# A change to a kernel

A Trainium2 kernel in Tile. Each change is traced through the code before it is run; then its result is given, and at the end why.

## The inputs

From the reference program:

~~~python
D_MODEL = 1024
BATCH = 1
SEQ = 256
DEPTH = 2
MIX_A = D_MODEL // 2
RET_HEADS = 4
RET_HEAD_DIM = (D_MODEL - MIX_A) // RET_HEADS
RET_WIDTH = RET_HEADS * RET_HEAD_DIM
IN_COLS = 2 * MIX_A + 4 * RET_WIDTH
CONV_WIDTH = 31
RET_CHUNK = 128
ROPE_BASE = 10000.0
S5_GROUP = 16
S5_GROUPS = D_MODEL // S5_GROUP
S5_STATE = 64
D_FF = 4 * D_MODEL
N_EVEN = (DEPTH + 1) // 2
N_ODD = DEPTH // 2
EPS = 1e-6
N_A_LAYERS = DEPTH // 2
N_B_LAYERS = DEPTH - N_A_LAYERS
SSM_EXPAND = 2
D_INNER = SSM_EXPAND * D_MODEL
SSM_HEAD_DIM = 64
SSM_HEADS = D_INNER // SSM_HEAD_DIM
SSM_GROUPS = 4
SSM_HPG = SSM_HEADS // SSM_GROUPS
D_STATE = 128
CONV_WIDTH_2 = 4
CONV_CH = D_INNER + 2 * SSM_GROUPS * D_STATE
SSM_IN = D_INNER + CONV_CH + SSM_HEADS
CHUNK = 128
ATT_HEADS = 16
KV_HEADS = 4
HEAD_DIM = 64
Q_PER_KV = ATT_HEADS // KV_HEADS
ATT_WIDTH = ATT_HEADS * HEAD_DIM
KV_WIDTH = KV_HEADS * HEAD_DIM
WINDOW = 128
BLOCK = WINDOW
ROPE_THETA = 10000.0
PLE_DIM = 256
def setup_inputs(seed=0):
    out = dict(first_inputs(seed))
    for name, value in second_inputs(seed + 1).items():
        if name != "x":
            out[name + "_2"] = value
    return out
def setup_inputs(seed=0):
    import zlib
    import numpy as np
    out = dict(_drawn_inputs(seed))
    spreads = {}
    factors = {'conv_b': 8.0,
     'cln_g': 5.84,
     'cln_b': 8.0,
     's5_lam_re': 64.0,
     'ssm_conv_b_2': 2.882,
     'kv_norm_w_2': 7.831,
     'k_norm_w_2': 8.0,
     'attn_norm_w_2': 8.0,
     'q_norm_w_2': 8.0,
     'attn_sinks_2': 64.0,
     'ple_norm_w_2': 8.0}
    for name, (base, spread) in spreads.items():
        noise = np.random.default_rng([zlib.crc32(name.encode()), seed]).standard_normal(out[name].shape)
        drawn = base * np.exp(spread * noise) if base else spread * noise
        out[name] = jnp.asarray(drawn.astype(out[name].dtype))
    for name, factor in factors.items():
        out[name] = (out[name] * factor).astype(out[name].dtype)
    return out
~~~

## The kernel

This version passes the check below. Parts that the changes do not touch are left out, as marked.

~~~python
import math
from contextlib import ExitStack, contextmanager, nullcontext
import numpy as np
import concourse.bass as bass
from concourse import mybir
F32 = mybir.dt.float32
F32R = mybir.dt.float32r
I32 = mybir.dt.int32
AF = mybir.ActivationFunctionType
ALU = mybir.AluOpType
ADD, SUB, MUL, MAX, MIN, POW = ALU.add, ALU.subtract, ALU.mult, ALU.max, ALU.min, ALU.pow
AX = mybir.AxisListType
P = 128
D = 1024
EPS = 1e-6
NEG = -1.0e30
COL = {}
_n = 0
for _name, _w in (("c", 8), ("conv_w", 124), ("conv_b", 4), ("ssm_conv_w", 96), ("ssm_conv_b", 24),
                  ("s5_d", 8), ("lam_re", 64), ("lam_im", 64), ("log_step", 64), ("norm_g", 32), ("ssm_norm", 8),
                  ("kv_norm", 8), ("attn_norm", 8), ("ple_norm", 16), ("cln_g", 4), ("cln_b", 4), ("ssm_gnorm", 16)):
    COL[_name] = (_n, _n + _w)
    _n += _w
NCOL = _n
CON = {}
_n = 0
for _name, _w in (("ident", 128), ("tri", 128), ("invf", 32), ("eye16", 16), ("negssd", 128), ("neg0", 128),
                  ("neg1", 256), ("rot", 256)):
    CON[_name] = (_n, _n + _w)
    _n += _w
    if _name == "eye16":
# ... lines 32 to 43 stand in the diff
TA = 0
TB = 1
TC = 2
TD = 0
TE = 1
TF = 1
TG = 1
CB = 20
CC = 12
CD = 12
CE = 14
G1 = 2
G2 = 3
K1 = 1
K3 = 1
K6 = 1
K2 = 0
K4 = 1
K5 = 0
E1 = 0
E2 = 0
E3 = 0
UG = 4
GM = 1
LEAD = 8
TK = 3
XA = 2
XB = 7
NPRE = 0
NP2 = 2
NP3 = 2
WS = 2
PIE = [[1, 1, ()], [4, 8, ()], [4, 4, ()], [4, 8, ()], [4, 8, (2, 6)], [1, 1, ()], [1, 1, ()], [1, 1, ()]]
PSS = 0
T2 = 0
T3 = 0
T4 = 0
T0 = 0
NW = 7
def _constants():
    c = np.zeros((P, NCON), np.float32)
    def put(name, a):
        lo, hi = CON[name]
        c[:, lo:hi] = np.asarray(a, np.float32).reshape(P, hi - lo)
    i = np.arange(P)
    put("ident", np.eye(P))
    put("tri", (i[:, None] <= i[None, :]))
    put("negssd", np.where(i[:, None] <= i[None, :], 0.0, NEG))
    put("neg0", np.where(i[None, :] <= i[:, None], 0.0, NEG))
    j = np.arange(256) - P
    put("neg1", np.where((j[None, :] <= i[:, None]) & (i[:, None] - j[None, :] < 128), 0.0, NEG))
    inv = np.float32(10000.0) ** (-np.arange(0, 128, 2, dtype=np.float32) / np.float32(128))
    ang = (np.arange(256, dtype=np.float32)[:, None] * inv.astype(np.float32)[None, :]).astype(np.float64)
    rot = np.concatenate([np.cos(ang), np.sin(ang)], 1).reshape(2, P, 128).transpose(1, 0, 2)
    put("rot", rot)
    invf = np.float32(10000.0) ** (-(np.arange(32, dtype=np.float32) * np.float32(2.0) / np.float32(64)))
    put("invf", np.broadcast_to(invf, (P, 32)))
    put("eye16", (i[:, None] % 16) == np.arange(16)[None, :])
    g = 1.0 - 2.0 ** (-5.0 - np.arange(4))
    n = np.arange(-P, 256)
    dec = g[None, :, None] ** np.abs(i[:, None, None] - n[None, None, :]) * (128.0 ** -0.5)
    dec = dec.reshape(P, 4 * 384).astype(np.float32)
    return c, dec
def _units(w):
    k, n = w.shape
    return np.ascontiguousarray(
        w.reshape(k // 512, 4, P, n // 512, 512).transpose(3, 0, 2, 1, 4).reshape(n // 512, k // 512, P, 2048))
ALL = ("mix0", "mlp0", "mix1", "mlp1", "normf", "ssd", "ple0", "attn", "ple1")
def tile_body(ctx, tc, A, out, phases=ALL):
    nc = tc.nc
    V, S, G, T = nc.vector, nc.scalar, nc.gpsimd, nc.tensor
    PSUM = bass.MemoryType.PSUM
    cst = ctx.enter_context(tc.tile_pool(name="cst", bufs=1))
# ... lines 117 to 120 left out
    dr = ctx.enter_context(tc.tile_pool(name="dr", bufs=1, space=bass.MemoryType.DRAM))
# ... lines 122 to 141 left out
    fill = []
    gen = []
    def tick(n=1, todo=fill):
# ... lines 145 to 150 left out
    def drain(todo=fill):
# ... lines 152 to 157 left out
    S.dma_start(cols[:, :8], A["cols"][:, :8])
    x = [cst.tile([P, D], F32, name=f"x{t}") for t in range(2)]
    identr = cst.tile([P, P], F32R, name="identr")
    def load_con():
        nc.sync.dma_start(cols[:, 8:], A["cols"][:, 8:])
        nc.sync.dma_start(con, A["con"][:, :NRES])
        S.copy(identr, con[:, :P])
    def load_x():
        for t in range(2):
            nc.sync.dma_start(x[t], A["x"][t * P:(t + 1) * P, :])
# ... lines 168 to 174 left out
    def con_late(name, pool):
        lo, hi = CON[name]
        t_ = pool.tile([P, hi - lo], F32, name=nm(name))
        S.dma_start(t_, A["con"][:, lo:hi])
# ... lines 179 to 181 left out
    G.memset(ones, 1.0)
    half = cst.tile([P, 64], F32, name="half")
    G.memset(half, -0.5)
    halfpi = cst.tile([P, 1], F32, name="halfpi")
    G.memset(halfpi, math.pi / 2)
    def row(src, pool=None):
        r = (pools["row"].tile([P, D], F32, tag="row", name=nm("row"), bufs=1) if pool is None else
             pool.tile([P, D], F32, name=nm("row")))
        if src is not None:
            w = src.shape[-1]
            G.dma_start(r[:, :w], src.partition_broadcast(P))
# ... lines 193 to 195 left out
    def split(s, w=2048):
# ... lines 197 to 199 left out
        for i in range(max(na, nv)):
# ... lines 201 to 203 left out
            if i < nv:
                a, b = i * w // nv, (i + 1) * w // nv
                (G if lo_pool and lo_pool.pop(0) or i in slow else V).tensor_tensor(out=l[:, a:b], in0=s[:, a:b], in1=h[:, a:b].bitcast(F32), op=SUB)
# ... lines 207 to 216 left out
    def behind(*todo):
        with ExitStack() as es:
            for i in todo:
                es.enter_context(tc.issue_after(i))
            yield
    def unit(ap, w=None):
        with behind(*(gates.pop(0) if gates else ())):
# ... lines 224 to 261 left out
    def linear(W, xh, xl, nlist, consume, kgs=None, hook=None, late=None, w=None, ks=None, tag="a",
# ... lines 263 to 266 left out
        while i < len(nlist):
# ... lines 268 to 280 left out
            for n, t, kk in order:
# ... lines 282 to 284 left out
                for kg, k in kk:
                    wh, wl = us[n, kg]
                    kt = kg * 4 + k
                    mm3(ps, xh[:, kt, t * P:(t + 1) * P], xl[:, kt, t * P:(t + 1) * P], wh[:, k], wl[:, k],
                        (kg, k) == ks[0], (kg, k) == ks[-1])
                flush()
                if kk[-1] == ks[-1]:
                    after = consume(t, n, ps)
                    if after:
                        held.append(after)
# ... lines 295 to 299 left out
    def to_T(srcs, xh, xl, kt0, t, scale=1.0, w=None):
# ... lines 301 to 315 left out
        return S.mul(h, pv, scale).ins, V.scalar_tensor_tensor(l, pv, scale, h.bitcast(F32), op0=MUL, op1=SUB).ins
    junk = cst.tile([P, 512], mybir.dt.bfloat16, name="junk")
    def rstd_of(t, half_of=False, keep=None):
# ... lines 319 to 325 left out
        G.tensor_tensor(out=r, in0=v, in1=half[:, :1], op=POW)
        return r
    def new_T(hp, nk=8, tag="xT", bufs=1):
        xh = hp.tile([P, nk, 256], F32R, tag=tag + "h", name=nm(tag + "h"), bufs=bufs)
        xl = hp.tile([P, nk, 256], F32R, tag=tag + "l", name=nm(tag + "l"), bufs=bufs)
        return xh, xl
    def norm_a(t, hf, r, tag="t"):
        xr = scaled(t, hf, r)
        return turn(xr, tag)
    def scaled(t, hf, r):
        xr = tmp("xr")
        S.activation(xr, x[t][:, hf * 512:(hf + 1) * 512], AF.Identity, scale=r)
        return xr
    def turn(xr, tag="t"):
        ps = bank(tag)
        for k in range(4):
            T.transpose(ps[:, k * P:(k + 1) * P], xr[:, k * P:(k + 1) * P], ident)
        return ps
    def norm_b(t, hf, ps, w, shift, xh, xl):
        h = tmp("hT").rearrange("p (k n) -> p k n", k=4)
        for i in range(4):
            k = hf * 4 + i
            S.activation(h[:, i], ps[:, i * P:(i + 1) * P], AF.Identity, scale=w[:, k:k + 1], bias=shift[:, k:k + 1])
        hi = xh[:, hf * 4:hf * 4 + 4, t * P:(t + 1) * P]
        return (S.copy(hi, h).ins,
                V.tensor_tensor(xl[:, hf * 4:hf * 4 + 4, t * P:(t + 1) * P], h, hi.bitcast(F32), op=SUB).ins)
    def raw_T(t, src, xh, xl, w):
        for hf in range(2):
            to_T([src[:, hf * 512 + i * P:hf * 512 + (i + 1) * P] for i in range(4)], xh, xl, hf * 4, t,
                 w=None if w is None else w[:, hf * 4:hf * 4 + 4])
    def prep_raw(pool, half_of, keep, tag="xT", w=None):
        def go():
            prepared["xT"] = new_T(pool, tag=tag)
            norm_raw(0, half_of, keep, prepared["xT"], w)
        return go
    def norm_raw(t, half_of, keep, xT, w=None):
        rstd_of(t, half_of, keep)
        held.append(lambda: raw_T(t, x[t], *xT, w))
    def exp_(o, z, sc):
        ln2 = math.log(2.0)
        hi = 0.693359375
        w = z.shape[-1]
        y, k, r, pl, ik = (sc[:, i * w:(i + 1) * w] for i in range(5))
        magic = 12582912.0
        V.tensor_scalar(y, z, -87.0, 88.0, op0=MAX, op1=MIN)
        V.tensor_scalar(k, y, 1.0 / ln2, magic, op0=MUL, op1=ADD)
        V.tensor_scalar(k, k, magic, None, op0=SUB)
        V.scalar_tensor_tensor(r, k, -hi, y, op0=MUL, op1=ADD)
        V.scalar_tensor_tensor(r, k, hi - ln2, r, op0=MUL, op1=ADD)
        V.tensor_scalar(ik.bitcast(I32), k, 127.0, 8388608.0, op0=ADD, op1=MUL)
        V.tensor_scalar(pl, r, 1.0 / 5040.0, None, op0=MUL)
        for n in (720.0, 120.0, 24.0, 6.0, 2.0, 1.0):
            V.scalar_tensor_tensor(pl, pl, 1.0 / n, r, op0=ADD, op1=MUL)
        V.scalar_tensor_tensor(o, pl, 1.0, ik, op0=ADD, op1=MUL)
    cact = cst.tile([P, 8], F32, name="cact")
    cth = small(8, "cth")
    S.activation(cth, colp("c"), AF.Tanh, scale=0.5)
    V.scalar_tensor_tensor(cth, cth, 1.0, colp("c"), op0=ADD, op1=MUL)
    act_done = V.tensor_scalar(cact, cth, 0.5, None, op0=MUL)
    mod = {}
    def ada(layer, b, scan=False):
        ps = bank("t" if scan and b == 2 else "f")
        rs = pools["row"].tile([P, 512], F32, tag="rs", name=nm("rs"), bufs=1)
        (G if scan else V).memset(rs, 0.0)
        G.dma_start(rs[0:P:32], A["ada_b"][layer].rearrange("(b j n) -> b j n", b=3, j=4)[b])
        for kt in range(8):
            if layer + b == 0 and kt % 3 or scan and kt % WS:
                s = wp.tile([P, 2048], F32, tag="wh", name=nm("st"))
            elif "sa" in pools:
# ... lines 395 to 408 stand in the diff
                last = T.matmul(ps[32 * j:32 * j + 32, :], cact[:, kt:kt + 1].to_broadcast([P, 32]),
                                s[:, j * 512:(j + 1) * 512], start=(kt == 0), stop=(kt == 7))
            mod["last"] = last.ins
            yield
        if (layer, b) in PA:
            for j in range(4):
                T.matmul(ps[32 * j:32 * j + 32, :], ones[:, :1].to_broadcast([P, 32]),
                         sums[:, j * 512:(j + 1) * 512], start=True, stop=True)
        if scan:
            bias, rs = rs, tmp("rz")
            S.copy(rs, ps)
            G.tensor_tensor(out=rs, in0=rs, in1=bias, op=ADD)
        else:
            V.tensor_tensor(rs, ps, rs, op=ADD)
        names = (("shift", "scale"), ("gate", "shift2"), ("scale2", "gate2"))[b]
        if b:
            d = dr.tile([4, 512], F32, name=nm("modd"))
            G.dma_start(d, rs[0:P:32, :])
            for q in range(2):
                if "gate" in names[q]:
                    mod[layer, names[q]] = d[2 * q:2 * q + 2, :].rearrange("a n -> (a n)")
        p2 = bank("f")
        for i in range(4):
            T.transpose(p2[:, i * P:(i + 1) * P], rs[:, i * P:(i + 1) * P], ident)
        pv = p2.rearrange("p (i a j e) -> p a j i e", i=4, a=2, j=2)
        for q in range(2):
            if "gate" in names[q]:
                continue
            m = cst.tile([P, 2, 4], F32, name=nm("modc"))
            mod[layer, names[q]] = mc = m.rearrange("p j i -> p (j i)")
            if "shift" in names[q]:
                (S.copy if scan else V.tensor_copy)(m, pv[:, q, :, :, 0])
            elif scan:
                a = layer * 16 + (8 if b else 0)
                S.activation(m, pv[:, q, :, :, 0], AF.Identity, bias=1.0)
                G.tensor_tensor(out=mc, in0=mc, in1=colp("norm_g")[:, a:a + 8], op=MUL)
            else:
                a = layer * 16 + (8 if b else 0)
                mod["modc"] = V.scalar_tensor_tensor(m, pv[:, q, :, :, 0], 1.0,
                                       colp("norm_g")[:, a:a + 8].rearrange("p (j i) -> p j i", j=2),
                                       op0=ADD, op1=MUL).ins
    def add_gated(t, n, ps, gate):
        sl = slice(n * 512, (n + 1) * 512)
        w = tmp("gt")
        V.tensor_tensor(w, ps, gate[:, sl], op=MUL)
        mod["x"] = V.tensor_tensor(x[t][:, sl], x[t][:, sl], w, op=ADD).ins
    def early():
        if "mix1" in phases:
            s5_tables()
        if "attn" in phases:
            pos_tables()
    def mix0():
        with tc.tile_pool(name="m0", bufs=1, reuse_waits="tile") as hp:
            xh, xl = new_T(pp)
            pss = {}
            first = ada(0, 0)
            for kt in range(8):
                if kt == XA:
                    load_con()
                if kt == XB:
                    load_x()
                next(first)
            for t in range(2):
                r = rstd_of(t)
                for hf in range(2):
                    pss[t, hf] = norm_a(t, hf, r, "rv"[t])
            tick(1, [first])
            def norm(t):
                for hf in range(2):
                    done = norm_b(t, hf, pss[t, hf], mod[0, "scale"], mod[0, "shift"], xh, xl)
# ... lines 479 to 482 left out
            with behind(mod["modc"]):
                tick(E2, gen)
            done = norm(0)
            with behind(*done):
                tick(E3, gen)
            gates.extend([()] * UG + [done[:1]] * (4 - UG))
            pools["sa"] = pools["sums"] = hp
# ... lines 490 to 498 left out
            def c_a(t, n, ps):
# ... lines 500 to 506 left out
                def after():
# ... lines 508 to 510 left out
                    S.mul(apad[:, :, 15 + t * P:15 + (t + 1) * P], p2.rearrange("p (c n) -> p c n", c=4), 0.5)
# ... lines 512 to 552 left out
            def retained(t):
# ... lines 554 to 564 left out
                G.tensor_tensor(out=rr, in0=ss, in1=half[:, :4], op=POW)
# ... lines 566 to 581 left out
            def conv():
                for c in (0, 2):
# ... lines 584 to 593 left out
                    outs.extend(o)
            taps, outs = [conv()], []
            W = A["w_in"]
            linear(W, xh, xl, [0, 1], c_a, late=lambda: norm(1), hook=lambda t, n: tick(TA), tag=("r", "a"))
            lo_pool.extend(LO)
# ... lines 599 to 602 left out
            nc.sync.dma_start(dec, A["dec"].rearrange("p (h a n) -> p h a n", h=4, a=3))
# ... lines 604 to 610 left out
            gate = row(mod[0, "gate"])
            wo = {}
            for kg in (1, 0):
                for n in range(2):
                    wo[n, kg] = unit(A["w_out"][n, kg])
# ... lines 616 to 633 left out
            def normed(t):
# ... lines 635 to 644 left out
                G.tensor_tensor(out=r, in0=v, in1=half[:, :1], op=POW)
# ... lines 646 to 648 left out
            def gained(t, y):
# ... lines 650 to 660 left out
                S.mul(h, z.rearrange("p (c n) -> p c n", c=4), 0.5)
# ... lines 662 to 695 left out
    def norm_mlp(layer, t, xT):
        r = rstd_of(t)
        xrs = [scaled(t, hf, r) for hf in range(2)]
        def pe():
            pss = [turn(xr, tag) for xr, tag in zip(xrs, "tf")]
            for hf in range(2):
                norm_b(t, hf, pss[hf], mod[layer, "scale2"], mod[layer, "shift2"], *xT)
        held.append(pe)
    def mlp(layer):
        with tc.tile_pool(name=f"mlp{layer}", bufs=1, reuse_waits="tile") as hp, psum(f"mlp{layer}", acc=4):
            pools["sums"] = hp
# ... lines 707 to 711 left out
            gate = row(mod[layer, "gate2"])
            if layer == 1:
                mod["wf"] = row(A["norm_f"], hp)
            mod["gate"] = [mod["x"]] if GM else []
            W1, W2 = A["w_fc1"][layer], A["w_fc2"][layer]
            acc = {}
            nstep = [0]
            def step():
                if layer == 0:
                    nstep[0] += 1
                    if nstep[0] % G1 == 0:
                        with behind(*mod["gate"]):
# ... lines 724 to 727 left out
            def fc1(g):
# ... lines 729 to 738 left out
                for n in (2 * g, 2 * g + 1):
                    us = [unit(W1[n, kg]) for kg in range(2)]
                    for c0 in (0, 2):
                        ps = pa()
                        for j in range(2):
                            sl = slice((c0 + j) * P, (c0 + j + 1) * P)
                            for kt in range(8):
                                wh, wl = (u_[:, kt % 4, sl] for u_ in us[kt // 4])
                                o = ps[:, j * 256:(j + 1) * 256]
                                T.matmul(o, wh, xh[:, kt], start=kt == 0, stop=False)
                                T.matmul(o, wh, xl[:, kt], start=False, stop=False)
                                T.matmul(o, wl, xh[:, kt], start=False, stop=kt == 7)
# ... lines 751 to 759 left out
            def fc2(g):
                hh, hl = hid.pop(g)
                us = {(n, kg): unit(W2[n, 2 * g + kg]) for kg in range(2) for n in range(2)}
                for n, t, kgs in ([(n, t, (0, 1)) for t in range(2) for n in range(2)] if g == 3 else
# ... lines 764 to 766 left out
                    for kg in kgs:
                        wh, wl = us[n, kg]
                        for k in range(4):
                            kt = kg * 4 + k
                            mm3(acc[t, n], hh[:, kt, t * P:(t + 1) * P], hl[:, kt, t * P:(t + 1) * P],
                                wh[:, k], wl[:, k], g == 0 and kt == 0, g == 3 and kt == 7)
# ... lines 773 to 796 left out
        V.tensor_scalar(k, k, magic, None, op0=SUB)
# ... lines 798 to 803 left out
        S.activation(cs, k, AF.Sin, scale=-1.0, bias=halfpi)
        return sn, cs
    def s5_tables():
# ... lines 807 to 814 left out
            at[0] += w
            return sc[:, at[0] - w:at[0]]
        def tc_():
            return tl(128).rearrange("p (e c) -> p e c", e=2)
        lr, dt, z, mag, li = tl(), tl(), tl(), tl(), colp("lam_im")
        es = tl(320)
        exp_(dt, colp("log_step"), es)
        V.tensor_scalar(lr, colp("lam_re"), -1e-4, None, op0=MIN)
        V.tensor_tensor(z, lr, dt, op=MUL)
        exp_(mag, z, es)
        ang = tl()
        V.tensor_tensor(ang, li, dt, op=MUL)
        sn, cs = sincos(ang, 64, tl)
        t1, t2 = tl(), tl()
        free = [tl(128) for _ in range(4)] + [es[:, :128], es[:, 128:256]]
        def cmul(a, b):
            o = free.pop().rearrange("p (e c) -> p e c", e=2)
            V.tensor_tensor(t1, a[:, 0], b[:, 0], op=MUL)
            V.tensor_tensor(t2, a[:, 1], b[:, 1], op=MUL)
            V.tensor_tensor(o[:, 0], t1, t2, op=SUB)
            V.tensor_tensor(t1, a[:, 0], b[:, 1], op=MUL)
            V.tensor_tensor(t2, a[:, 1], b[:, 0], op=MUL)
            V.tensor_tensor(o[:, 1], t1, t2, op=ADD)
            return o
        a1 = tc_()
        V.tensor_tensor(a1[:, 0], mag, cs, op=MUL)
        V.tensor_tensor(a1[:, 1], mag, sn, op=MUL)
        f0, nr, den = tc_(), tl(), tl()
        V.tensor_scalar(nr, a1[:, 0], -1.0, None, op0=ADD)
        V.tensor_tensor(t1, lr, lr, op=MUL)
        V.tensor_tensor(t2, li, li, op=MUL)
        V.tensor_tensor(den, t1, t2, op=ADD)
        V.reciprocal(den, den)
        V.tensor_tensor(t1, nr, lr, op=MUL)
        V.tensor_tensor(t2, a1[:, 1], li, op=MUL)
        V.tensor_tensor(t1, t1, t2, op=ADD)
        V.tensor_tensor(f0[:, 0], t1, den, op=MUL)
        V.tensor_tensor(t1, a1[:, 1], lr, op=MUL)
        V.tensor_tensor(t2, nr, li, op=MUL)
        V.tensor_tensor(t1, t1, t2, op=SUB)
        V.tensor_tensor(f0[:, 1], t1, den, op=MUL)
        fk = [f0]
        for k in range(3):
            fk.append(cmul(fk[k], a1))
        a2 = cmul(a1, a1)
        ak = [a1, a2, cmul(a2, a1), cmul(a2, a2)]
        for d in range(2):
            sl = slice(d * 32, d * 32 + 32)
            for k in range(4):
                S.copy(pw[:, :, sl, k], fk[3 - k if d == 0 else k][:, :, sl])
                S.copy(po[:, :, sl, k], ak[k if d == 0 else 3 - k][:, :, sl])
            S.copy(a4[:, d, 0], ak[3][:, :, sl])
            S.mul(a4[:, d, 1, 0], ak[3][:, 1, sl], -1.0)
            S.copy(a4[:, d, 1, 1], ak[3][:, 0, sl])
    def s5_gen(hp):
        pw, po = s5["pw"], s5["po"]
        Ed = dr.tile([2, P, 8, 512], F32, name="Ed")
        Od = dr.tile([2, P, 8, 512], F32, name="Od")
        Kd = dr.tile([2, 16, 8, 2, 2, 112], F32, name="Kd")
        s5["Ed"], s5["Od"], s5["Kd"] = Ed, Od, Kd
        kk = [hp.tile([P, 8, 4, 16], F32, name=nm("kk")) for _ in range(2)]
        bds = []
        for z in range(2):
            bd = hp.tile([P, 2, 4, 32], F32, name=nm("bd"))
            G.memset(bd, 0.0)
            bds.append(bd)
# ... lines 881 to 887 stand in the diff
            def p4(tab, e):
                return tab[:, e, c0:c0 + 4].unsqueeze(3).to_broadcast([P, 4, 4, 16])
            et = hp.tile([P, 2, 4, 4, 16], F32, tag="et", name=nm("et"), bufs=2)
            for e in range(2):
                e2 = hp.tile([P, 4, 4, 16], F32, tag="e2", name=nm("e2"))
                V.tensor_tensor(et[:, e], p4(pw, 0), w4(bi if e else br), op=MUL)
                V.tensor_tensor(e2, p4(pw, 1), w4(br if e else bi), op=MUL)
                V.tensor_tensor(et[:, e], et[:, e], e2, op=ADD if e else SUB)
            bd = bds[q % 2]
            for g in range(2):
                ps_ = slice(64 * g, 64 * g + 64)
                S.copy(bd[ps_, :, :, g * 16:g * 16 + 16], et[ps_, :, :, 0 if d else 3])
            ps = pt()
            for e in range(2):
                for i in range(2):
                    T.transpose(ps[:, (e * 2 + i) * P:(e * 2 + i + 1) * P],
# ... lines 904 to 910 stand in the diff
                o2 = hp.tile([P, 4, 4, 16], F32, tag="e2", name=nm("o2"))
                o4 = oo[:, e, :, ls, :]
                S.mul(oo[:, e, :, l0], ci if e else cr, -1.0 if e else 1.0)
                V.tensor_tensor(o4, p4(po, 0), w4(ci if e else cr), op=MUL)
                V.tensor_tensor(o2, p4(po, 1), w4(cr if e else ci), op=MUL)
                if e == 0:
                    V.tensor_tensor(o4, o4, o2, op=SUB)
                else:
# ... lines 919 to 925 stand in the diff
                for j in range(4):
                    T.matmul(kp[32 * j:32 * j + 32, :64], bd[:, e, j, :],
                             oo[:, e, j, d:d + 4].rearrange("p l n -> p (l n)"), start=(e == 0), stop=(e == 1))
            S.copy(kk[d][:, q % 8].rearrange("p l n -> p (l n)"), kp[:, :64])
            yield
        kc = scratch(896).rearrange("p (g l n) -> p g l n", g=8, l=7)
        kf4, kb4 = kk
        S.copy(kc[:, :, 4:7].rearrange("p g l n -> p g (l n)"), kf4[:, :, 1:4].rearrange("p g l n -> p g (l n)"))
        S.copy(kc[:, :, 0:3].rearrange("p g l n -> p g (l n)"), kb4[:, :, 0:3].rearrange("p g l n -> p g (l n)"))
        V.tensor_tensor(kc[:, :, 3], conp("eye16").unsqueeze(1).to_broadcast([P, 8, 16]),
                        colp("s5_d").unsqueeze(2).to_broadcast([P, 8, 16]), op=MUL)
        V.tensor_tensor(kc[:, :, 3], kc[:, :, 3], kf4[:, :, 0], op=ADD)
        V.tensor_tensor(kc[:, :, 3], kc[:, :, 3], kb4[:, :, 3], op=ADD)
        for j in range(4):
            for g in range(2):
                p0 = 32 * j + 16 * g
                nc.sync.dma_start(Kd[j % 2, :, :, j // 2, g, :], kc[p0:p0 + 16].rearrange("p g l n -> p g (l n)"))
    def prep_mix1():
        r = rstd_of(0)
        prepared.update(xrs=[scaled(0, hf, r) for hf in range(2)])
    def mix1():
        xrs = take(prep_mix1)["xrs"]
        with tc.tile_pool(name="m1", bufs=1, reuse_waits="tile") as hp, psum("m1", ys=4):
            def big(n):
                return hp.tile([P, 4096], F32, tag="eo", name=nm(n), bufs=2)
            ready = {}
            def get(n):
                for k_ in ((0, 0), (0, 1), (1, 0), (1, 1))[len(ready):n]:
                    ready[k_] = unit(A["w_glu"][k_])
            Es = [big("E").rearrange("p (q n) -> p q n", q=8) for _ in range(2)]
            def load_E(d):
                for ib in range(2):
                    mod["E"] = nc.sync.dma_start(Es[d][:, ib * 4:ib * 4 + 4], s5["Ed"][d][:, ib * 4:ib * 4 + 4]).ins
            load_E(0)
            ud = [u_.bitcast(F32).rearrange("p k n -> p (k n)").rearrange("p (c f n) -> p c f n", c=16, f=2)
                  for u_ in new_T(pp)]
            for u_ in ud:
                for f in range(2):
                    G.memset(u_[64 * f:64 * f + 64, :, 1 - f], 0.0)
            zero = hp.tile([P, P], F32R, name="zero")
            S.mul(zero, ident, 0.0)
            pick = tmp("pick").rearrange("p (j h s n) -> p j h s n", j=4, h=2, s=4)
            iv = ident.rearrange("p (j h n) -> p j h n", j=4, h=2)
            for s_ in range(4):
                S.copy(pick[:, :, :, s_], iv)
            wu, su = (hp.tile([P, 32], F32, name=nm("wu")) for _ in range(2))
            for o, c in ((wu, mod[1, "scale"]), (su, mod[1, "shift"])):
                ps = pa()
                for j4 in range(4):
                    T.matmul(ps[:, j4 * 8:(j4 + 1) * 8], pick[:, j4].rearrange("p h s n -> p (h s n)"), c,
                             start=True, stop=True)
                S.copy(o.rearrange("p (a j) -> p j a", j=4), ps[:, :32].rearrange("p (j a) -> p j a", j=4))
            with tc.tile_pool(name="m1e", bufs=1) as h5:
                st = [h5.tile([P, 65, 64], F32, tag=f"st{d}", name=nm("st5")) for d in range(2)]
                load_E(1)
                Tm = scratch().rearrange("p (c n) -> p c n", n=64)
                for f in range(2):
                    kd = s5["Kd"][f].rearrange("c a b g w -> c (a b g) w")
                    for t in range(4):
                        p0 = 64 * f + 16 * t
                        nc.sync.dma_start(Tm[p0:p0 + 16], kd[:, :, 16 * (3 - t):16 * (3 - t) + 64])
                get(NPRE)
                rows = [bank("ys") for _ in range(4)]
                tick(T0)
                for t in range(2):
                    if t:
# ... lines 992 to 1000 left out
                for b in range(4):
# ... lines 1002 to 1012 left out
                    for f_ in range(2):
                        q0 = slice(64 * f_, 64 * f_ + 64)
                        (G if f_ else V).tensor_tensor(out=ud[b // 2][q0, (b % 2) * 8:(b % 2) * 8 + 8, f_],
# ... lines 1016 to 1059 left out
                def load_O(d, ib):
                    for e in range(2):
                        for g in range(2):
                            q0 = slice(64 * g, 64 * g + 64)
                            G.dma_start(Oz[d, ib, e][q0, g].rearrange("p (q c) n -> p q (c n)", q=4),
                                        s5["Od"][d][q0, ib * 4:ib * 4 + 4, e * 256:(e + 1) * 256])
                def clear_O(d, ib):
                    for e in range(2):
                        for g in range(2):
                            G.memset(Oz[d, ib, e][64 * g:64 * g + 64, 1 - g], 0.0)
# ... lines 1070 to 1101 left out
                with tc.issue_after(mod["last"]) if "last" in mod else nullcontext():
# ... lines 1103 to 1117 left out
                for j in range(4):
# ... lines 1119 to 1134 left out
                    for f in range(2):
                        kt = f * 4 + j
                        pv = ps.rearrange("p (s f c) -> p f c s", s=4, f=2)[:, f]
                        h = zh[:, kt, :].rearrange("p (c s) -> p c s", s=4)
                        l = zl[:, kt, :].rearrange("p (c s) -> p c s", s=4)
                        S.mul(h, pv, 0.5)
                        V.scalar_tensor_tensor(l, pv, 0.5, h.bitcast(F32), op0=MUL, op1=SUB)
                gate = row(mod[1, "gate"])
# ... lines 1143 to 1158 left out
                linear(A["w_glu"], zh, zl, [0, 1, 2, 3], c_glu, hook=lambda t, n: tick(T4), km=K2, ks=[(f, j) for j in range(4) for f in range(2)], tag="ys", ready=ready)
    def norm_twice(t):
        ys, ss = [], small(4, "ss4")
        for hf in range(2):
            sl = slice(hf * 512, (hf + 1) * 512)
            y = tmp("y")
            V.tensor_tensor(y, x[t][:, sl], mod["wf"][:, sl], op=MUL)
            S.activation(junk, y, AF.Square, scale=1.0 / 32.0, accum_out=ss[:, hf:hf + 1])
            S.activation(junk, x[t][:, sl], AF.Square, scale=1.0 / 32.0, accum_out=ss[:, 2 + hf:3 + hf])
            ys.append(y)
# ... lines 1169 to 1172 left out
        G.tensor_tensor(out=r, in0=v, in1=half[:, :2], op=POW)
        xrs = []
        for y in ys:
            xr = tmp("xr")
            S.activation(xr, y, AF.Identity, scale=r[:, 0:1])
            xrs.append(xr)
# ... lines 1179 to 1186 left out
    def norm_ssd(t, xT):
# ... lines 1188 to 1196 left out
        held.append(pe)
    def ssd():
        with tc.tile_pool(name="ssd", bufs=1, reuse_waits="tile") as hp, psum("ssd", d=2, y=2):
# ... lines 1200 to 1203 left out
            S.dma_start(nss, A["con"][:, lo:hi_])
# ... lines 1205 to 1208 left out
            S.dma_start(wdt, A["ssm_dt_w"])
            wdh, wdl = (hp.tile([P, 8, 32], F32R, name=nm("wd")) for _ in range(2))
            hrow = hp.tile([P, 3, 32], F32, name="hrow")
            S.dma_start(hrow, A["ssm_rows"].rearrange("a h -> (a h)").partition_broadcast(P))
# ... lines 1213 to 1222 left out
            linear(A["ssm_z"], xh, xl, [0], c_z)
            pv = pt()
            for kt in range(8):
                mm3(pv[:32, :256], wdh[:, kt], wdl[:, kt], xh[:, kt], xl[:, kt], kt == 0, kt == 7)
# ... lines 1227 to 1237 left out
            es = hp.tile([P, 320], F32, name="es")
            y_ = y.rearrange("p t h -> p (t h)")
            exp_(y_, y_, es)
# ... lines 1241 to 1250 left out
            exp_(ea_, hrow[:, 1], es)
            V.scalar_tensor_tensor(dta, dt, -1.0, ea_.unsqueeze(1).to_broadcast([P, 2, 32]), op0=MUL, op1=MUL)
            W = A["ssm_xbc"]
            cw = colp("ssm_conv_w").rearrange("p (b k) -> p b k", k=4)
            cb = colp("ssm_conv_b")
            def xbc(n, post):
                us = [unit(W[n, kg]) for kg in range(2)]
                for m2 in range(2):
                    ps = pa()
                    for mi in range(2):
                        m = m2 * 2 + mi
                        for kt in range(8):
                            wh, wl = us[kt // 4]
                            a_, b_ = wh[:, kt % 4, m * P:(m + 1) * P], wl[:, kt % 4, m * P:(m + 1) * P]
                            o = ps[:, mi * 256:(mi + 1) * 256]
                            T.matmul(o, a_, xh[:, kt, :], start=(kt == 0), stop=False)
                            T.matmul(o, a_, xl[:, kt, :], start=False, stop=False)
                            T.matmul(o, b_, xh[:, kt, :], start=False, stop=(kt == 7))
# ... lines 1269 to 1290 left out
            S.mul(nac, pc[:, :64].rearrange("p (t h) -> p t h", t=2), -1.0)
# ... lines 1292 to 1313 left out
            S.mul(bt.rearrange("p g n -> p (g n)"), pb, 0.5)
            cbs = {}
            def decay(g, hq):
                if hq == 0:
# ... lines 1318 to 1322 left out
                    S.mul(cbs[g], cbp[:, :256], 0.25)
                for h2 in range(2):
# ... lines 1325 to 1336 left out
                    (G if (hq * 2 + h2) in DG else V).tensor_tensor(
# ... lines 1338 to 1340 left out
            def mixed(g, t):
# ... lines 1342 to 1352 left out
                G.tensor_tensor(out=y3, in0=y3, in1=hb(hrow[:, 2]), op=MUL)
                if t == 0:
# ... lines 1355 to 1359 left out
                    S.mul(sts[g], sp, 0.5)
# ... lines 1361 to 1372 left out
                G.tensor_tensor(out=r1, in0=v1, in1=half[:, :1], op=POW)
# ... lines 1374 to 1379 left out
            for g in range(4):
                for t in range(2):
                    xs[t, g] = hp.tile([P, 512], F32, tag=f"xs{t}", name=nm("xs"), bufs=2)
                def post(m2, th, ac, g=g):
                    V.scalar_tensor_tensor(ac, th, 1.0, ac, op0=ADD, op1=MUL)
                    def after():
                        for t in range(2):
# ... lines 1387 to 1389 left out
                            S.mul(xs[t, g][:, m2 * 256:(m2 + 1) * 256], p2[:, :256], 0.5)
                    return after
                for m2, after in enumerate(xbc(g, post)):
# ... lines 1393 to 1405 left out
                    elif PO == 3:
                        if m2 == 0:
                            after()
                        else:
                            held.append(after)
                if g < 3:
                    linear(A["ssm_z"], xh, xl, [g + 1], c_z, hook=lambda t, n: mixed(n - 1, t))
# ... lines 1413 to 1415 left out
            def lin2(g0, hook=None):
                us = {(n, g): unit(A["ssm_out"][n, g]) for g in (g0, g0 + 1) for n in range(2)}
# ... lines 1418 to 1441 left out
    def ple(i):
        with tc.tile_pool(name=f"ple{i}", bufs=1, reuse_waits="tile") as hp, psum(f"ple{i}", acc=4):
            ph, pl = new_T(hp, 2, "pT")
            for t in range(2):
                pin = hp.tile([P, 256], F32, tag="pin", name=nm("pin"), bufs=2)
                S.dma_start(pin, A["p"][i, t * P:(t + 1) * P, :])
# ... lines 1448 to 1450 left out
            nc.sync.dma_start(s, A["ple_proj"][i])
# ... lines 1452 to 1474 left out
            linear(A["ple_gate_w"][i], xh, xl, [0, 1], c, km=0)
    s_at = {}
    def pos_tables():
# ... lines 1478 to 1484 left out
        S.dma_start(pi, A["positions"])
# ... lines 1486 to 1495 left out
    def attn():
        with tc.tile_pool(name="attn", bufs=1, reuse_waits="tile") as hp, psum("attn", s=2, o=2):
            sc = s_at["sc"]
            nrow = hp.tile([P, 2, 64], F32, name="nrow")
            S.dma_start(nrow, A["qk_norm"].rearrange("a h -> (a h)").partition_broadcast(P))
            sink = hp.tile([P, 16], F32, name="sink")
            S.dma_start(sink, A["sinks"].partition_broadcast(P))
# ... lines 1503 to 1507 left out
            for a in range(2):
# ... lines 1509 to 1512 left out
                tabs.append(tb)
# ... lines 1514 to 1530 left out
            def head_rstd(ps, nh, mul, eps, t):
# ... lines 1532 to 1535 left out
                V.tensor_scalar(ss, ss, mul, eps, op0=MUL, op1=ADD)
                r = small(nh, f"hr{nh}")
                G.tensor_tensor(out=r, in0=ss, in1=half[:, :nh], op=POW)
# ... lines 1539 to 1557 left out
            linear(A["kv_w"], xh, xl, [0], c_kv, w=colp("kv_norm"))
# ... lines 1559 to 1602 left out
                        V.tensor_tensor(nb[:, :npb], nb[:, :npb], sink[:, hsl], op=MAX)
                        V.tensor_scalar(nb[:, :npb], nb[:, :npb], -1.0, None, op0=MUL)
                        V.tensor_tensor(mx[:, hsl], nb[:, :npb], sink[:, hsl], op=ADD)
                        for a, h in enumerate(hb):
                            S.activation(pr[h % 8 // 2][:, h % 2, :nk], ps[:, a * nk:(a + 1) * nk], AF.Exp,
                                         scale=rq[:, t, h:h + 1], bias=nb[:, a:a + 1], accum_out=den[:, h:h + 1])
            def values(t, h8):
                pr = prs[t, h8]
                o = ops[t, h8] = bank("o")
                pT = {}
                for hq in range(2):
                    for b in range(t + 1):
                        p2 = pt()
                        for i in range(4):
                            T.transpose(p2[:, i * P:(i + 1) * P],
                                        pr[hq * 2 + i // 2][:, i % 2, b * P:(b + 1) * P], ident)
                        pT[b] = hp.tile([P, 512], F32, tag="pT", name=nm("pT"), bufs=4)
                        (V.tensor_copy if b else S.copy)(pT[b], p2)
                    for i in range(4):
                        hh = hq * 4 + i
                        kv = (h8 * 8 + hh) // 4
                        for b in range(t + 1):
                            T.matmul(o[:, hh * 64:(hh + 1) * 64], pT[b][:, i * P:(i + 1) * P],
                                     vt[b][:, kv * 64:kv * 64 + 64], start=(b == 0), stop=(b == t))
            def ended(t):
                mx, den = mxs[t], dens[t]
                S.activation(mx, mx, AF.Exp)
                V.tensor_tensor(den, den, mx, op=ADD)
                V.tensor_scalar(den, den, 2.0, None, op0=MUL)
                V.reciprocal(den, den)
                V.tensor_scalar(den, den, rs[:, t:t + 1], None, op0=MUL)
                for h8 in range(2):
                    sl = slice(h8 * 512, (h8 + 1) * 512)
                    o = tmp("o")
                    V.tensor_tensor(o.rearrange("p (h i) -> p h i", h=8), ops[t, h8].rearrange("p (h i) -> p h i", h=8),
                                    den[:, h8 * 8:(h8 + 1) * 8].unsqueeze(2).to_broadcast([P, 8, 64]), op=MUL)
                    V.tensor_tensor(o, o, gt[t][:, sl], op=MUL)
                    to_T([o[:, i * P:(i + 1) * P] for i in range(4)], oh, ol, h8 * 4, t)
            after = {(0, 1): lambda: scores(0, 0), (1, 0): lambda: scores(0, 1), (1, 1): lambda: values(0, 0),
                     (0, 2): lambda: (values(0, 1), scores(1, 0)), (0, 3): lambda: (values(1, 0), scores(1, 1)),
                     (1, 2): lambda: (ended(0), values(1, 1))}
            def hook(t, n):
                if (t, n) in after:
                    after[t, n]()
            linear(A["attn_in"], xh, xl, [0, 1], c_q, hook=hook, km=0, w=colp("attn_norm"))
            linear(A["attn_in"], xh, xl, [2, 3], c_g, hook=hook, km=0, w=colp("attn_norm"))
            ended(1)
            def c_o(t, n, ps):
                sl = slice(n * 512, (n + 1) * 512)
                V.tensor_tensor(x[t][:, sl], x[t][:, sl], ps, op=ADD)
                if n == 1:
                    x_done(t)
            linear(A["attn_out"], oh, ol, [0, 1], c_o)
    def soon(name, f):
        prep[:] = (f if isinstance(f, tuple) else (f,)) if name in phases else ()
    with tc.tile_pool(name="first", bufs=1, reuse_waits="tile") as fb, psum("p1", t=1, f=1, a=2):
        pools["row"] = fb
        if "mix0" in phases or "mlp0" in phases:
            fill.extend([ada(0, 1), ada(0, 2)])
        if "mix0" in phases:
            soon("mlp0", prep_mlp(0))
            pieces[:] = PIE[0]
            with psum("m0", r=2, v=2):
                mix0()
        else:
            early()
        drain()
# ... lines 1670 to 1676 stand in the diff
                mlp(0)
            flush()
# ... lines 1679 to 1685 stand in the diff
            mix1()
        drain()
        if "mlp1" in phases:
            soon("ssd", (prep_ssd, prep_ssd1))
            pieces[:] = PIE[3]
            mlp(1)
    with tc.tile_pool(name="second", bufs=1, reuse_waits="tile") as fb, psum("p2", t=2, a=2):
        pools["row"] = fb
        if "ssd" in phases:
            soon("ple0", prep_ple0)
            pieces[:] = PIE[4]
            ssd()
        with tc.tile_pool(name="late", bufs=1, reuse_waits="tile") as lp:
            pools["late"] = lp
            if "ple0" in phases:
                soon("attn", prep_attn)
                pieces[:] = PIE[5]
                ple(0)
            if "attn" in phases:
                soon("ple1", prep_ple1)
                pieces[:] = PIE[6]
                attn()
            if "ple1" in phases:
                pieces[:] = PIE[7]
                ple(1)
    if "ple1" not in phases:
        for t in range(2):
            nc.sync.dma_start(out[t * P:(t + 1) * P, :], x[t])
def host_arrays(i):
    f = lambda k: np.asarray(i[k])
    con, dec = _constants()
    cols = np.zeros((P, NCOL), np.float32)
    def put(name, a):
        lo, hi = COL[name]
        cols[:, lo:hi] = a.reshape(P, hi - lo)
    def s5cols(a):
        r = a.shape[3:]
        a = a.reshape((2, 2, 8, 2, 2, 64) + r)
        a = np.moveaxis(a, (3, 5, 0, 1, 2, 4), (0, 1, 2, 3, 4, 5))
        return np.ascontiguousarray(a.reshape((P, 64) + r))
    put("c", f("c")[0].reshape(8, P).T)
    put("conv_w", f("conv_w")[0].reshape(31, 4, P).transpose(2, 1, 0))
    put("conv_b", f("conv_b")[0].reshape(4, P).T)
    put("ssm_conv_w", f("ssm_conv_w_2")[0].reshape(4, 24, P).transpose(2, 1, 0))
    put("ssm_conv_b", f("ssm_conv_b_2")[0].reshape(24, P).T)
    d5 = f("s5_d")[0].reshape(2, 8, 2, 2, 16).transpose(0, 1, 3, 2, 4).reshape(8, 4, 2, 16)
    put("s5_d", d5.transpose(1, 2, 3, 0))
    put("lam_re", s5cols(f("s5_lam_re")[0]))
    put("lam_im", s5cols(f("s5_lam_im")[0]))
    put("log_step", s5cols(np.broadcast_to(f("s5_log_step")[0][:, :, None], (2, 64, 64))))
    put("norm_g", f("norm_g").reshape(4, 8, P).transpose(2, 0, 1))
    put("cln_g", f("cln_g")[0].reshape(4, P).T)
    put("cln_b", f("cln_b")[0].reshape(4, P).T)
    put("ssm_gnorm", f("ssm_gnorm_w_2")[0].reshape(16, P).T)
    put("ssm_norm", f("ssm_norm_w_2")[0].reshape(8, P).T)
    put("kv_norm", f("kv_norm_w_2").reshape(8, P).T)
    put("attn_norm", f("attn_norm_w_2")[0].reshape(8, P).T)
    put("ple_norm", f("ple_norm_w_2").reshape(2, 8, P).transpose(2, 0, 1))
    a = {"cols": cols, "con": con, "dec": dec, "x": f("x")[0], "ada_b": f("ada_b")}
    a["ada_w"] = np.ascontiguousarray(f("ada_w").reshape(2, 8, P, 3, 2048).transpose(0, 3, 1, 2, 4))
    a["norm_g"] = f("norm_g")
    a["w_in"], a["w_out"] = _units(f("w_in")[0]), _units(f("w_out")[0])
    a["w_fc1"] = np.stack([_units(f("w_fc1")[l]) for l in range(2)])
    a["w_fc2"] = np.stack([_units(f("w_fc2")[l]) for l in range(2)])
    bc = [s5cols(f(k)[0]) for k in ("s5_b_re", "s5_b_im")]
    bc += [s5cols(f(k)[0].transpose(0, 1, 3, 2)) for k in ("s5_c_re", "s5_c_im")]
    a["s5_bc"] = np.stack(bc, 1).reshape(P, 4, 16, 4, 16).transpose(0, 2, 1, 3, 4)
# ... lines 1753 to 1782 left out
~~~

## The check

Each version is built for the chip and then run in the instruction-level simulator with its race detector on. The run must end, and the outputs must be finite and agree with the reference within bounds. A version can fail by a data race, a semaphore race, a deadlock, NaN or inf, wrong values, a read of memory that it has not written, or a refusal by the build. The simulator fills memory that was never written with NaN and refuses most reads of bytes that still belong to an earlier tile. Tile gives a tile its slot at its first write; tiles of one tag take their slots in the order in which the code first writes them, while other ready work may be reordered; a deadlock over slots is found when the kernel is built. The race detector takes semaphore waits and drains, with what follows from them, as order. Queue order serves between TensorE's matmuls and transposes, except in the row-tile case below; on another engine it does not order a compute instruction's write after an earlier compute instruction's read, whatever the distance. It also counts as data races, when nothing orders them, two engines on one PSUM bank and 32-partition quadrant, reads included; two matmuls from different row tiles of one tiling mode into one bank and quadrant; and two Pool instructions in which different Q7 cores both read or both write the same 16 partitions, the cores being counted from each operand's start partition. A wait on an engine's compute instruction covers its earlier compute instructions. Most reads of SBUF or PSUM bytes last written under another tensor's name are refused, padding included.

## Change 1, to the kernel above

~~~diff
--- before.py
+++ after.py
@@ -32,12 +32,15 @@
         NRES = _n
 NCON = _n
 NSA = 3
+RQ = EQ = OQ = 1
+A11 = 0
+KV = ()
 PO = 1
 SX = 1
 NDE = 4
 DG = (0, 2)
 FT = 1
-PA = ()
+PA = ((1, 0),)
 SB = 1
 PQ = 0
 LO = [1, 0, 1, 1, 1, 1, 1, 1, 0, 1, 0, 0]
@@ -395,14 +398,18 @@
                 s = pools["sa"].tile([P, 2048], F32, tag="sa", name=nm("sa"), bufs=NSA if layer == 0 else 1)
             else:
                 s = stp.tile([P, 2048], F32, tag="st", name=nm("st"))
-            with behind(*([mod["E"]] if scan and b == 1 else [])):
+            with behind(*([mod["E"]] if scan and b == 1 + A11 else [])):
                 (G if (layer, b) in PA and PQ else nc.sync).dma_start(s, A["ada_w"][layer, b, kt])
             if (layer, b) in PA:
                 if kt == 0:
                     sums = pools["sums"].tile([P, 2048], F32, tag="sum", name=nm("sum"), bufs=1)
                     S.mul(sums, s, cact[:, :1])
                 else:
-                    G.scalar_tensor_tensor(sums, s, cact[:, kt:kt + 1], sums, op0=MUL, op1=ADD)
+                    if kt in KV:
+                        V.scalar_tensor_tensor(sums, s, cact[:, kt:kt + 1], sums, op0=MUL, op1=ADD)
+                    else:
+                        S.mul(s, s, cact[:, kt:kt + 1])
+                        G.tensor_tensor(out=sums, in0=sums, in1=s, op=ADD)
                 yield
                 continue
             for j in range(4):
@@ -881,7 +888,7 @@
         for q in range(16):
             d, c0 = q // 8, q * 4
             raw = hp.tile([P, 4, 4, 16], F32, tag="raw", name=nm("raw"), bufs=2)
-            G.dma_start(raw, A["s5_bc"][:, q])
+            (G, nc.sync, S)[RQ].dma_start(raw, A["s5_bc"][:, q])
             br, bi, cr, ci = (raw[:, e] for e in range(4))
             def w4(a_):
                 return a_.unsqueeze(2).to_broadcast([P, 4, 4, 16])
@@ -904,7 +911,7 @@
                                 et[:, e, 2 * i:2 * i + 2].rearrange("p c t n -> p (c t n)"), ident)
             es = tmp("es")
             S.copy(es, ps)
-            G.dma_start(Ed[d, :, q % 8], es)
+            (G, nc.sync, S)[EQ].dma_start(Ed[d, :, q % 8], es)
             oo = hp.tile([P, 2, 4, 5, 16], F32, tag="oo", name=nm("oo"), bufs=2)
             l0, ls = (4, slice(0, 4)) if d else (0, slice(1, 5))
             for e in range(2):
@@ -919,7 +926,7 @@
                     ov = o4.rearrange("p c l n -> p c (l n)")
                     V.scalar_tensor_tensor(ov, ov, -1.0, o2.rearrange("p c l n -> p c (l n)"), op0=MUL, op1=SUB)
             for e in range(2):
-                G.dma_start(Od[d, :, q % 8, e * 256:(e + 1) * 256].rearrange("p (c w) -> p c w", c=4),
+                (G, nc.sync, S)[OQ].dma_start(Od[d, :, q % 8, e * 256:(e + 1) * 256].rearrange("p (c w) -> p c w", c=4),
                             oo[:, e, :, ls, :].rearrange("p c l n -> p c (l n)"))
             kp = pt()
             for e in range(2):
@@ -1670,7 +1677,7 @@
         with tc.tile_pool(name="s5g", bufs=1, reuse_waits="tile") as gp:
             if "mix1" in phases:
                 gen.append(s5_gen(gp))
-                fill.append(ada(1, 0))
+                fill.extend([ada(1, 0)] + [ada(1, 1)] * A11)
             if "mlp0" in phases:
                 soon("mix1", prep_mix1)
                 pieces[:] = PIE[1]
@@ -1679,7 +1686,7 @@
             drain()
             drain(gen)
         if "mlp1" in phases or "mix1" in phases:
-            fill.extend([ada(1, 1, True), ada(1, 2, True)])
+            fill.extend([ada(1, 1, True)] * (1 - A11) + [ada(1, 2, True)])
         if "mix1" in phases:
             soon("mlp1", prep_mlp(1))
             pieces[:] = PIE[2]
~~~

### Trace

1. The hunks, in order.
   - Hunk 1: new names `RQ = EQ = OQ = 1`, `A11 = 0`, `KV = ()`. `PA` goes from empty to `((1, 0),)`.
   - Hunk 2, in `ada`: the gate on `mod["E"]` tests `b == 1 + A11`. The accumulation into `sums` (tag "sum", [128, 2048] F32, 8 KiB per partition) becomes `S.mul` in place on `s` plus `G.tensor_tensor`, with a V variant for `kt in KV`.
   - Hunks 3 to 5, in `s5_gen`: the DMAs of `raw`, `Ed` and `Od` go through `(G, nc.sync, S)[...]`.
   - Hunks 6 and 7: the `fill` lists use `A11`.

2. Constants. `(G, nc.sync, S)[1]` is `nc.sync`. `b == 1 + A11` is `b == 1`, as before. `[ada(1, 0)] + [ada(1, 1)] * 0` is `[ada(1, 0)]`; the spare `ada(1, 1)` is a generator that never starts, because `ada` contains `yield`, so it emits nothing. `[ada(1, 1, True)] * 1 + [ada(1, 2, True)]` is the old list. Hunks 6 and 7 leave the program unchanged.

3. Which calls take the PA branch? Only `(layer, b) == (1, 0)`, which is non-scan and runs from `fill` during `mlp(0)`. The condition `PA and PQ` with `PQ = 0` keeps the weight DMA on `nc.sync`. `kt in KV` is always false, so the V line is dead.

4. The loop by hand.
   - kt = 0: DMA into `s`; `S.mul(sums, s, cact[:, :1])` writes all 2048 columns on 128 partitions, so `sums` is fully initialised before any read.
   - kt = 3: DMA into a fresh `s`; `S.mul(s, s, cact[:, 3:4])`; then `G.tensor_tensor(out=sums, in0=sums, in1=s, op=ADD)`.
   - kt = 7: the same with column 7. The ninth resume leaves the loop and emits four matmuls with `ones[:, :1].to_broadcast([P, 32])` as stationary and `sums[:, j * 512:(j + 1) * 512]` as moving operand.
   
   Column n of quadrant j becomes the sum over p of the sum over kt of `cact[p, kt] * w[kt, p, j*512+n]`, the same sum that the eight accumulating matmuls gave. The order of the fp32 additions differs. The values agree.

5. Are the operands legal? `S.mul` takes a [P, 1] multiplier; the Trainium skill's ScalarE page allows scale as a per-partition pointer operand. `S.mul` with a pointer stood in the older PA branch too, but that branch was dead, so this builder form is not proved by the printed lines; other calls reach the same engine feature with `S.activation(..., scale=r)`. `G.tensor_tensor` has SBUF operands only, all fp32, with no PSUM, and is used elsewhere (`rs + bias`). The Pool form of `scalar_tensor_tensor` is gone, so its legality no longer matters.

6. Is in-place `S.mul(s, s, ...)` a hazard? One instruction reads and writes the same address element by element, with no shifted overlap. Its chain is DMA write, S read and write, G read, then the next tile's DMA write. Each link is a recorded access of a tile, so Tile emits the waits. `sums` is written by S at kt = 0, then by G seven times, then read by TensorE. Successive G additions start at partition 0 in all operands, so each Q7 core stays on its own 16 partitions. This closes as ordered.

7. PSUM. `ps = bank("f")` with one "f" bank in `psum("p1", t=1, f=1, a=2)`. Formerly `ps` was first written at kt = 0 and held for eight trips; now its first write is after the loop. Could `p2 = bank("f")` block on it? `V.tensor_tensor(rs, ps, rs, op=ADD)` reads `ps` before the transposes write `p2`, so `ps` is free by then. The bank is held for less time. Other "f" users in `mlp(0)`, such as `norm_mlp` with `zip(xrs, "tf")`, can only get it earlier. Each of the four matmuls has `start=True, stop=True` and writes a different 32-partition quadrant, so none clears another's bits. They are column tiles with all 128 rows, not different row tiles.

8. Does `ones` hold 1.0 in column 0? `G.memset(ones, 1.0)` writes it before any of this. Its tile line is left out, so its dtype is not printed.

9. Where does `sums` live? `pools["sums"] = hp` at the top of `mlp` rebinds to the mlp0 pool before `step()` first ticks. Could the generator outlive that pool, since `drain()` stands after `mlp(0)`? Nine resumes are needed. `nstep[0] % G1 == 0` with `G1 = 2` makes a gated block every second step. `fc1` and `fc2` step 16 times each, 32 steps in all; if every third step (`G2 = 3`) ticks `fill`, that is 10 ticks, above nine. The call sites of `step()` and the ticking lines 724 to 727 are left out, so the count is not proved, but it has a small margin.

10. Space: 8 KiB is added to the mlp0 pool. The pool's other tiles are partly left out, so no total can be formed. The weight tile `s` keeps its tag and count.

11. Slot order. Tag "sum" has one tile. Tag "sa" or "st" tiles are first written by sync DMAs in the old order, and each is now released by G (by S at kt = 0) rather than TensorE. Does that wait form a cycle? S needs only the DMA and `cact`; G needs S's output and its own previous addition. `behind(*mod["gate"])` puts edges only on the gating instruction's engine, V, and the loop body has no V work now. Neither link returns to the DMA's own successors. No cycle is found.

12. `mod["last"]` is no longer set by `ada(1, 0)`. `mix1` reads it under `if "last" in mod`. `ada(0, ...)` set it earlier and the scanned `ada(1, 1, True)` sets it again, so any value found is an instruction already traced.

13. The moved DMAs. `raw` is [128, 4, 4, 16] F32 from `A["s5_bc"][:, q]`, whose host shape is [128, 16, 4, 4, 16]: no cast. `Ed[d, :, q % 8]` is [128, 512] from `es`. The `Od` store is [128, 4, 64], with `oo` stepping 80 elements per c and 64 contiguous. No transpose, accumulate or cast, so HWDGE is allowed. Descriptors for `Od` are 128 × 4 = 512 runs over 16 engines, 32 each, far below the 65,535 limit on the DMA page.

14. Does the move lose an order? `Ed` is written and later read by sync in `load_E`. The DMA page says one queue does not order a dependent read, so a completion wait is required. `Ed` and `Od` are tiles of the `dr` pool, so Tile records write and read and emits that wait; likewise for `Od`, now written by sync and read by `G.dma_start` in `load_O`. The two-buffer tags `raw` and `oo` get their reuse waits from the recorded DMA accesses.

15. Could sync block itself? An `Ed` store for trip q waits on `es`, which needs S, the transposes and `raw` of trip q. `raw`'s load precedes it in code and, for its buffer, waits on the readers of trip q−2. Weight loads queued behind a store are delayed, while the store's inputs need no later weight load. Head-of-line delay, then, not a cycle.

16. Weighing. No printed line yields a race, stale read, wrong sum or cycle. The riskiest new access is G's read-modify-write of `sums` and its final read by TensorE; the kt = 0 `S.mul` covers every byte and Tile orders the rest. The residual risks are the 8 KiB in the mlp0 pool and the unseen tick count. The forecast is a pass.

Verdict before the run: it passes the check (chance of passing: 83 in 100).

### Result

The version passed the check.

## Why change 1 passed

A near version was refused by the build:

~~~text
ValueError: I-1959: Engine Pool is invalid for TensorScalarPtr instruction. Must be DVE. A scalar_tensor_tensor runs only on the Vector engine (DVE), and the compiler refuses the program. Use nc.vector.scalar_tensor_tensor
  line 761, in fc1: step()
  line 728, in step: tick(1)
  line 149, in tick: next(todo[0])
  line 407, in ada: G.scalar_tensor_tensor(sums, s, cact[:, kt:kt + 1], sums, op0=MUL, op1=ADD)
~~~

From that version to this one:

~~~diff
--- before.py
+++ after.py
@@ -35,4 +35,5 @@
 RQ = EQ = OQ = 1
 A11 = 0
+KV = ()
 PO = 1
 SX = 1
@@ -405,5 +406,9 @@
                     S.mul(sums, s, cact[:, :1])
                 else:
-                    G.scalar_tensor_tensor(sums, s, cact[:, kt:kt + 1], sums, op0=MUL, op1=ADD)
+                    if kt in KV:
+                        V.scalar_tensor_tensor(sums, s, cact[:, kt:kt + 1], sums, op0=MUL, op1=ADD)
+                    else:
+                        S.mul(s, s, cact[:, kt:kt + 1])
+                        G.tensor_tensor(out=sums, in0=sums, in1=s, op=ADD)
                 yield
                 continue
~~~

The place most likely to break is the accumulation for `(1, 0)`, which `PA = ((1, 0),)` brings to life. While `PA` was `()`, the old `G.scalar_tensor_tensor(...)` was never reached, so its engine was never tested.

The near version reached it. Its build stopped at I-1959 in `ada`, called from `fc1` through `step` and `tick`: "Engine Pool is invalid for TensorScalarPtr instruction. Must be DVE." That rule comes from the message.

Here `KV = ()` makes `kt in KV` false on all seven trips from kt = 1 to 7. Each trip therefore runs `S.mul(s, s, cact[:, kt:kt + 1])` and `G.tensor_tensor(out=sums, in0=sums, in1=s, op=ADD)`. The per-partition factor is applied on ScalarE, whose skill page allows a pointer scale. Pool receives a plain two-tensor add in SBUF, a form the kernel already uses for `rs` and `bias`.

The sum is complete: `S.mul(sums, s, cact[:, :1])` writes all 2048 columns at kt = 0, seven adds follow, and the `ones` matmuls sum over partitions, as the eight accumulating matmuls did. The Vector branch under `KV` is legal by the message but not run.

On a chip. No chip run of this version is shown, and a pass in the simulator leaves that open.

The trace in hindsight. Steps 4 to 6 decided it: the sum equals the former one, Pool's operands are plain SBUF tensors, and step 5 notes that the Pool `scalar_tensor_tensor` is gone, though it leaves that form's legality open. The near run answers it: refused.

Step 9's tick count, step 10's space and step 8's dtype of `ones` rested on left-out lines. So did step 15's claim that the store's inputs need no later weight load, since the slots behind `tmp` and `pt` are not printed. The pass settles that the kernel builds, fits, finds no slot cycle and gives agreeing values; it does not give the tick count.

To carry over. When a constant change enables a branch that was dead, check every instruction in it for engine legality: a `scalar_tensor_tensor` with a per-partition pointer is refused on Pool, while a ScalarE multiply followed by a Pool `tensor_tensor` add built and passed here.
